# A change to a kernel

A Trainium2 kernel in Tile. Each change is traced through the code before it is run; then its result is given, and at the end why.

## The inputs

From the reference program:

~~~python
D_MODEL = 1024
BATCH = 1
SEQ = 2048
DEPTH = 1
CHUNK = 64
N_MIXERS = 3
PLE_DIM = 256
D_FF = 4 * D_MODEL
NORM_EPS = 1e-6
SSM_GROUP = 16
SSM_GROUPS = D_MODEL // SSM_GROUP
SSM_STATE = 64
DT_MIN = 1e-3
DT_MAX = 1e-1
CONV_WIDTH = 3
FOX_HEAD_DIM = 64
FOX_HEADS = D_MODEL // FOX_HEAD_DIM
Q_BLOCK = 128
N_SSM_LAYERS = len(range(0, DEPTH, N_MIXERS))
N_CONV_LAYERS = len(range(1, DEPTH, N_MIXERS))
N_FOX_LAYERS = len(range(2, DEPTH, N_MIXERS))
kernel_name = "interleaved_s5_shortconv_fox_trunk"
_drawn_inputs = setup_inputs
def setup_inputs(seed: int = 0) -> dict:
    key = jax.random.key(seed)
    ks = jax.random.split(key, 26)
    f32 = jnp.float32
    nrm = lambda k, shape, s: jax.random.normal(k, shape, f32) * s
    gain = lambda k, shape: 1.0 + 0.05 * jax.random.normal(k, shape, f32)
    ns, nc, nf = N_SSM_LAYERS, N_CONV_LAYERS, N_FOX_LAYERS
    G, P, H = SSM_GROUPS, SSM_STATE, SSM_GROUP
    lam_im_init = jnp.broadcast_to(jnp.arange(P, dtype=f32) * math.pi, (ns, G, P))
    return {
        "x": nrm(ks[0], (BATCH, SEQ, D_MODEL), 1.0),
        "p": nrm(ks[1], (DEPTH, BATCH, SEQ, PLE_DIM), 1.0),
        "norm_mix": gain(ks[2], (DEPTH, D_MODEL)),
        "norm_ffn": gain(ks[3], (DEPTH, D_MODEL)),
        "norm_ple": gain(ks[4], (DEPTH, D_MODEL)),
        "norm_final": gain(ks[5], (D_MODEL,)),
        "ssm_lam_re": -0.5 + 0.01 * jax.random.normal(ks[6], (ns, G, P), f32),
        "ssm_lam_im": lam_im_init + 0.01 * jax.random.normal(ks[7], (ns, G, P), f32),
        "ssm_log_dt": jax.random.uniform(ks[8], (ns, G), f32, math.log(DT_MIN), math.log(DT_MAX)),
        "ssm_b_re": nrm(ks[9], (ns, G, P, H), (2 * H) ** -0.5),
        "ssm_b_im": nrm(ks[10], (ns, G, P, H), (2 * H) ** -0.5),
        "ssm_c_re": nrm(ks[11], (ns, G, H, P), (2 * P) ** -0.5),
        "ssm_c_im": nrm(ks[12], (ns, G, H, P), (2 * P) ** -0.5),
        "ssm_d": nrm(ks[13], (ns, D_MODEL), 1.0),
        "ssm_w_glu": nrm(ks[14], (ns, D_MODEL, 2 * D_MODEL), D_MODEL ** -0.5),
        "conv_w_in": nrm(ks[15], (nc, D_MODEL, 3 * D_MODEL), D_MODEL ** -0.5),
        "conv_w": nrm(ks[16], (nc, CONV_WIDTH, D_MODEL), CONV_WIDTH ** -0.5),
        "conv_w_out": nrm(ks[17], (nc, D_MODEL, D_MODEL), D_MODEL ** -0.5),
        "fox_w_in": nrm(ks[18], (nf, D_MODEL, 3 * D_MODEL + FOX_HEADS), D_MODEL ** -0.5),
        "fox_b_f": 3.0 + 0.5 * jax.random.normal(ks[19], (nf, FOX_HEADS), f32),
        "fox_w_out": nrm(ks[20], (nf, D_MODEL, D_MODEL), D_MODEL ** -0.5),
        "mlp_w1": nrm(ks[21], (DEPTH, D_MODEL, D_FF), D_MODEL ** -0.5),
        "mlp_w2": nrm(ks[22], (DEPTH, D_FF, D_MODEL), D_FF ** -0.5),
        "ple_w": nrm(ks[23], (DEPTH, PLE_DIM, D_MODEL), PLE_DIM ** -0.5),
        "ple_gate_w": nrm(ks[24], (DEPTH, D_MODEL, D_MODEL), D_MODEL ** -0.5),
    }
def setup_inputs(seed=0):
    import zlib
    import numpy as np
    out = dict(_drawn_inputs(seed))
    spreads = {}
    factors = {'norm_mix': 2.73,
     'norm_ple': 26.102,
     'ssm_lam_re': 64.0,
     'ssm_log_dt': 2.669,
     'ssm_b_re': 10.042,
     'ssm_b_im': 9.838,
     'ssm_c_re': 3.74,
     'ssm_c_im': 10.011}
    for name, (base, spread) in spreads.items():
        noise = np.random.default_rng([zlib.crc32(name.encode()), seed]).standard_normal(out[name].shape)
        drawn = base * np.exp(spread * noise) if base else spread * noise
        out[name] = __import__('jax').numpy.asarray(drawn.astype(out[name].dtype))
    for name, factor in factors.items():
        out[name] = (out[name] * factor).astype(out[name].dtype)
    return out
~~~

## The kernel

This version passes the check below. Parts that the changes do not touch are left out, as marked.

~~~python
import math
from contextlib import ExitStack
import concourse.bass as bass
import concourse.tile as tile
from concourse import mybir
from concourse.masks import make_identity
from concourse._compat import with_exitstack
F32 = mybir.dt.float32
F32R = mybir.dt.float32r
I32 = mybir.dt.int32
AF = mybir.ActivationFunctionType
ALU = mybir.AluOpType
PSUM = bass.MemoryType.PSUM
DRAM = bass.MemoryType.DRAM
P = 128
L = 2048
D = 1024
G = 64
H = 16
S = 64
T = 8
C = 128
HALF = T * C
KT = D // P
DFF = 4 * D
PLE = 256
EPS = 1e-6
NOCT = 8
MAGIC = 12582912.0
SHARED = ("xl", "xn", "ym")
MANUAL = {mybir.EngineType.PE, mybir.EngineType.DVE, mybir.EngineType.Pool, mybir.EngineType.Activation}
# ... lines 32 to 55 left out
):
# ... lines 57 to 61 left out
    def tt(o, a, b, op):
        return dve.tensor_tensor(out=o, in0=a, in1=b, op=op)
    def mul(o, a, b):
        return tt(o, a, b, ALU.mult)
    def add(o, a, b):
        return tt(o, a, b, ALU.add)
    def sub(o, a, b):
        return tt(o, a, b, ALU.subtract)
    def ts(o, a, s1, op0, s2=None, op1=None):
        if s2 is None:
            return dve.tensor_scalar(out=o, in0=a, scalar1=s1, scalar2=None, op0=op0)
        return dve.tensor_scalar(out=o, in0=a, scalar1=s1, scalar2=s2, op0=op0, op1=op1)
    def stt(o, a, s, b, op0, op1):
        return dve.scalar_tensor_tensor(out=o, in0=a, scalar=s, in1=b, op0=op0, op1=op1)
    def f32(ap):
        return ap.bitcast(F32)
    const = ctx.enter_context(tc.tile_pool(name="const", bufs=1))
    small = ctx.enter_context(tc.tile_pool(name="small", bufs=2))
    actp = ctx.enter_context(tc.tile_pool(name="actp", bufs=32))
    ps_tp = ctx.enter_context(tc.tile_pool(name="ps_tp", bufs=2, space=PSUM))
    ps_s5 = ctx.enter_context(tc.tile_pool(name="ps_s5", bufs=2, space=PSUM))
    sums0 = ExitStack()
    ps_x = sums0.enter_context(tc.tile_pool(name="ps_x", bufs=2, space=PSUM))
    ps_mm = None
    wp = ctx.enter_context(tc.tile_pool(name="wp", bufs=11, side="right"))
    dram = ctx.enter_context(tc.tile_pool(name="dram", bufs=1, space=DRAM))
    w_d = dram.tile([NOCT, P, 8 * P], F32, name="w_d")
    v_d = dram.tile([NOCT, P, 8 * P], F32, name="v_d")
    k_d = dram.tile([G, H, 15 * H], F32, name="k_d")
    y_d = dram.tile([KT, P, T, C], F32, name="y_d")
    pp_d = dram.tile([2, T, P, D], F32, name="pp_d")
    ident = const.tile([P, P], F32, name="ident")
    make_identity(nc, ident)
    al = const.tile([P, 8, NOCT, 2, 2, 4], F32, name="al")
    carry = const.tile([P, 2, 32], F32, name="carry")
    dve.memset(carry, 0.0)
    g_ffn = const.tile([P, KT], F32, name="g_ffn")
    g_ple = const.tile([P, KT], F32, name="g_ple")
    def rstd_steps(ss, n, name, res):
        v = small.tile([P, T], F32, tag="rs_v", name=f"v_{name}")[:, :n]
        ts(v, ss, 1.0 / D, ALU.mult, EPS, ALU.add)
        yield
        h = small.tile([P, T], I32, tag="rs_h", name=f"h_{name}")[:, :n]
        ts(h, v.bitcast(I32), 1, ALU.logical_shift_right)
        yield
        hf = small.tile([P, T], F32, tag="rs_f", name=f"hf_{name}")[:, :n]
        dve.tensor_copy(out=hf, in_=h)
        yield
        yi = small.tile([P, T], I32, tag="rs_i", name=f"yi_{name}")[:, :n]
# ... lines 111 to 113 left out
        for k in range(3):
            q = small.tile([P, T], F32, tag="rs_q", name=f"q{k}_{name}")[:, :n]
# ... lines 116 to 119 left out
            y2 = small.tile([P, T], F32, tag=f"rs_y{k}", name=f"y{k}_{name}", bufs=4 if k == 2 else 2)[:, :n]
# ... lines 121 to 125 left out
    def rstd_of(ss, n, name):
        res = []
        for _ in rstd_steps(ss, n, name, res):
            pass
        return res[0]
    def stat_loads(hb):
        tiles = []
        for t in range(T):
            for k in range(2):
                tl = actp.tile([P, 512], F32, tag="act", name=f"xld_{hb}_{t}_{k}")
                sp.dma_start(out=tl, in_=xv[hb, :, t, k * 512:(k + 1) * 512])
                tiles.append((t, k, tl))
        return tiles
    def stat_squares(hb, tiles, ss=None):
        if ss is None:
            ss = small.tile([P, 2, T], F32, tag="ss", name=f"ss_{hb}", bufs=1)
        for t, k, tl in tiles:
            act.activation(tl, tl, AF.Square, accum_out=ss[:, k, t:t + 1])
        return ss
    def stat_steps(hb, ss, res):
        s1 = small.tile([P, T], F32, tag="s1", name=f"s1_{hb}")
        add(s1, ss[:, 0], ss[:, 1])
        yield
        yield from rstd_steps(s1[:, :], T, f"x{hb}", res)
    s5 = ExitStack()
    par = s5.enter_context(tc.tile_pool(name="par", bufs=1, side="right"))
    tmp = ExitStack()
    pr0 = tmp.enter_context(tc.tile_pool(name="pr0", bufs=1, side="right"))
    ldt = pr0.tile([P, G], F32, name="ldt")
    sp.dma_start(out=ldt, in_=log_dt[0].partition_broadcast(P))
    lamn = pr0.tile([G, 2, 2, S], F32, name="lamn")
# ... lines 157 to 159 left out
    bn = [pr0.tile([G, S, H], F32, name=f"bn{i}") for i in range(2)]
    cn = [pr0.tile([G, H, S], F32, name=f"cn{i}") for i in range(2)]
    gmix = pr0.tile([G, H], F32, name="gmix")
# ... lines 163 to 168 left out
    dn = pr0.tile([H, 2, 4, 32], F32, name="dn")
# ... lines 170 to 172 left out
    gn = pr0.tile([KT, 2, P], F32, name="gn")
# ... lines 174 to 176 left out
    sgn = pr0.tile([P, 1], F32, name="sgn")
    pool.memset(sgn[0:S], 1.0)
    pool.memset(sgn[S:P], -1.0)
    zpad = pr0.tile([P, KT, 7 * H], F32, name="zpad")
# ... lines 181 to 183 left out
    def ptile(name, shape=(P, G), dt=F32):
        return pr0.tile(list(shape), dt, name=name)
    startup = ExitStack()
    startup.enter_context(tc.manual_schedule(engines={mybir.EngineType.Activation}))
    tpl = ps_tp.tile([P, 2, G], F32, tag="tp", name="tp_lam")
# ... lines 189 to 194 left out
    z1 = par.tile([P, G + 1, H], F32, name="z1")
    z2 = par.tile([P, G, H], F32, name="z2")
    y1 = par.tile([P, G, H], F32, name="y1")
    y2 = par.tile([P, G, H], F32, name="y2")
    def turned(above, below, hh, nm, pool_=None, tag="s5"):
        if pool_ is None:
            ps = ps_x.tile([P, 2, 8, G], F32, tag="x", name=f"bc_{nm}_{hh}")[:, 0]
        else:
            ps = pool_.tile([P, 8, G], F32, tag=tag, name=f"bc_{nm}_{hh}")
        for h in range(8):
            for half, src in enumerate((above, below)):
                if half:
                    pe.matmul(ps[S:P, h], src(hh * 8 + h), ident[0:G, 0:G], start=True, stop=True)
                else:
                    pe.transpose(out=ps[0:S, h], in_=src(hh * 8 + h), identity=ident[0:G, 0:G])
        return ps[:, :].rearrange("p h g -> p g h")
# ... lines 211 to 239 left out
    th = ptile("th")
# ... lines 241 to 286 left out
    pw_r = par.tile([P, 9, G], F32, name="pw_r")
    pw_i = par.tile([P, 9, G], F32, name="pw_i")
# ... lines 289 to 319 left out
    zt = pr0.tile([P, G, H], F32, name="zt")
# ... lines 321 to 328 left out
    tps = ps_tp.tile([P, 64], F32, tag="tp", name="tp_small")
# ... lines 330 to 343 left out
    dg = par.tile([P, H, H], F32, name="dg")
# ... lines 345 to 349 left out
    for lo, n in ((1, 1), (2, 2), (4, 4)):
        q1 = pr0.tile([P, 4, G], F32, tag="q1", name=f"q1_{lo}", bufs=2)[:, :n]
        q2 = pr0.tile([P, 4, G], F32, tag="q2", name=f"q2_{lo}", bufs=2)[:, :n]
        q3 = pr0.tile([P, 4, G], F32, tag="q3", name=f"q3_{lo}", bufs=2)[:, :n]
        q4 = pr0.tile([P, 4, G], F32, tag="q4", name=f"q4_{lo}", bufs=2)[:, :n]
# ... lines 355 to 363 left out
    sq = small.tile([P, 2, NOCT, 4], F32, name="sq", bufs=1)
# ... lines 365 to 389 left out
    beside = []
    def tick(n=None):
        for _ in range(n or TICK):
            if beside:
                g = beside.pop(0)
                if next(g, StopIteration) is not StopIteration:
                    beside.append(g)
    W_DVE, V_DVE = (0, 1), (0, 2, 4, 6)
    TICK = 4
    class Octet:
        def __init__(self, o, hb, sb, nb, rstd, sink):
            self.o, self.hb, self.sb, self.nb, self.rstd, self.sink = o, hb, sb, nb, rstd, sink
            self.g0, self.nm = 8 * o, f"{hb}_{o}"
        def tile(self, name, shape, tag=None):
            tag = tag or name
            if self.hb == 0 and tag in SHARED:
                return wp.tile(list(shape), F32, tag="w", name=f"{name}_{self.nm}")
            return self.sb.tile(list(shape), F32, tag=tag, name=f"{name}_{self.nm}", bufs=self.nb.get(tag, 1))
        def load(self):
            self.xl = self.tile("xl", (P, T, P))
            sp.dma_start(out=self.xl, in_=xv[self.hb, :, :, self.o * P:(self.o + 1) * P])
        def norm(self, by_dve=False):
            o, xl = self.o, self.xl
            self.xn = self.tile("xn", (P, 8, T, H))
            for t in range(T):
                o_, i_, r_ = self.xn[:, :, t], xl[:, t].rearrange("p (g h) -> p g h", h=H), self.rstd[0][:, t:t + 1]
                if by_dve:
                    ts(o_, i_, r_, ALU.mult)
                else:
                    act.activation(o_, i_, AF.Copy, scale=r_)
            if self.hb:
                self.wm = self.tile("wm", (P, 8, P))
                sp.dma_start(out=self.wm[:].rearrange("p g m -> p (g m)"), in_=w_d[o])
        def turn(self):
            self.u = self.tile("u", (P, 8, C))
            for k in range(2):
                ps = ps_tp.tile([P, 4, C], F32, tag="tp", name=f"tpu_{self.nm}_{k}")
                for j in range(4):
                    pe.transpose(out=ps[:, j], in_=self.xn[:, 4 * k + j].rearrange("p t h -> p (t h)"),
                                 identity=ident)
                act.copy(self.u[:, 4 * k:4 * k + 4], ps)
        def powers(self, pw, sl):
            return pw[:, sl, self.g0:self.g0 + 8].rearrange("p k g -> p g k").unsqueeze(3).broadcast_to([P, 8, 8, H])
        def spread(self, z):
            return z[:, self.g0:self.g0 + 8].unsqueeze(2).broadcast_to([P, 8, 8, H])
        def outer(self, name, sl, za, zb, on_pool):
            eng = pool if on_pool else dve
            a_ = self.tile(name, (P, 8, 8, H))
            n = 4 if on_pool else 8
            for j in range(0, 8, n):
                js = slice(j, j + n)
                b_ = self.tile(f"{name}b{j}", (P, n, 8, H), tag="pa" if on_pool else "tm")
                for t, w, z in ((a_[:, js], pw_r, za), (b_, pw_i, zb)):
                    eng.tensor_tensor(out=t, in0=self.powers(w, sl)[:, js], in1=self.spread(z)[:, js], op=ALU.mult)
                    if not on_pool:
                        tick()
                eng.tensor_tensor(out=a_[:, js], in0=a_[:, js], in1=b_, op=ALU.add)
                if not on_pool:
                    tick()
            return a_
        def make_w(self):
            self.gm = self.outer("gm", slice(7, None, -1), z1, z2, self.o not in W_DVE)
        def turn_w(self):
            self.wm = self.gm[:].rearrange("p g s h -> p g (s h)")
            for k in range(2):
                ps = ps_tp.tile([P, 4, P], F32, tag="tp", name=f"tpw_{self.nm}_{k}")
                for j in range(4):
                    pe.transpose(out=ps[:, j], in_=self.gm[:, 4 * k + j].rearrange("p s h -> p (s h)"), identity=ident)
                act.copy(self.wm[:, 4 * k:4 * k + 4], ps)
            sp.dma_start(out=w_d[self.o], in_=self.wm.rearrange("p g m -> p (g m)"))
        def make_v(self):
            o, g0 = self.o, self.g0
            if self.hb:
                self.vm = self.tile("vm", (P, 8, 8, H))
                sp.dma_start(out=self.vm[:].rearrange("p g k h -> p (g k h)"), in_=v_d[o])
            else:
                self.vm = self.outer("vm", slice(1, 9), y1, y2, o not in V_DVE)
                sp.dma_start(out=v_d[o], in_=self.vm[:].rearrange("p g k h -> p (g k h)"))
        def make_k(self):
            o, g0 = self.o, self.g0
            if self.hb == 0:
                vm = self.vm
                kp = ps_s5.tile([P, 2, P], F32, tag="s5", name=f"kp_{self.nm}")
                for j in range(2):
                    for q in range(4):
                        g = g0 + 4 * j + q
                        lhs = z1[:, g:g + 2].rearrange("p g h -> p (g h)")
                        qs = slice(32 * q, 32 * q + 32)
                        pe.matmul(out=kp[qs, j, 0:H], lhsT=lhs, rhs=y1[:, g], start=True, stop=True,
                                  tile_position=(0, 32 * q))
                        pe.matmul(out=kp[qs, j, H:P], lhsT=lhs,
                                  rhs=vm[:, 4 * j + q, 0:7].rearrange("p k h -> p (k h)"), start=True, stop=True,
                                  tile_position=(0, 32 * q))
                kt = self.tile("kt", (P, 2, P))
                act.copy(kt, kp)
                self.kt = kt
        def place_k(self):
            o, g0 = self.o, self.g0
            if self.hb == 0:
                kt = self.kt
                add(kt[:, :, 0:H], kt[:, :, 0:H], dg[:, 2 * o:2 * o + 2])
                for q in range(4):
                    sp.dma_start(
                        out=k_d[g0:g0 + 8].rearrange("(j q) h r -> q h j r", q=4)[q, :, :, 7 * H:],
                        in_=kt[32 * q:32 * q + H])
            self.mm = self.tile("mm", (P, 8, P))
            for s in range(T):
                sp.dma_start(
                    out=self.mm[s * H:(s + 1) * H],
                    in_=k_d[g0:g0 + 8].rearrange("g h r -> h g r")[:, :, (7 - s) * H:(7 - s) * H + P])
        def sums(self):
            if self.hb == 0:
                self.xs = ps_x.tile([P, 2, 4, C], F32, tag="x", name=f"xs_{self.nm}")
                for i in range(4):
                    for c in range(2):
                        for e in range(2):
                            pe.matmul(self.xs[e * S:(e + 1) * S, c, i], self.wm[:, 2 * i + e, c * S:(c + 1) * S],
                                      self.u[:, 2 * i + e], start=True, stop=True)
                return
            self.xs = self.tile("xs", (P, 2, 4, C))
            for e in range(2):
                ps = ps_s5.tile([P, 4, C], F32, tag="s5", name=f"s{e}_{self.nm}")
                for i in range(4):
                    pe.matmul(out=ps[:, i], lhsT=self.wm[:, 2 * i + e], rhs=self.u[:, 2 * i + e], start=True, stop=True)
                for c in range(2):
                    act.copy(self.xs[e * S:(e + 1) * S, c], ps[c * S:(c + 1) * S])
        def scan(self):
            xs, o, i0 = self.xs, self.o, 4 * self.o
            tm = self.tile("tm", (P, 16 * (C // 2)))
            def amul(k, src, n):
                t_ = tm[:, :16 * n].rearrange("p (a n) -> p a n", n=n)
                a_ = al[:, k, o].rearrange("p a r i -> p (a r i)").unsqueeze(2).broadcast_to([P, 16, n])
                s_ = src.rearrange("p r i c -> p (r i) c").unsqueeze(1).broadcast_to([P, 2, 8, n])
                mul(t_, a_, s_)
                t4 = tm[:, :16 * n].rearrange("p (a r i n) -> p a r i n", a=2, r=2, i=4)
                return t4[:, 0], t4[:, 1, ::-1]
            for k in range(6 if self.hb else 7):
                l = 1 << k
                t1, t2 = amul(k, xs[:, :, :, l - 1::2 * l], C // (2 * l))
                yield
                dst = xs[:, :, :, 2 * l - 1::2 * l]
                add(dst, dst, t1)
                yield
                add(dst, dst, t2)
                yield
            cr = carry[:, :, i0:i0 + 4].unsqueeze(3)
            if self.hb == 0:
                for k in range(5, -1, -1):
                    l = 1 << k
                    t1, t2 = amul(k, xs[:, :, :, 2 * l - 1:C - 1:2 * l], C // (2 * l) - 1)
                    yield
                    dst = xs[:, :, :, 3 * l - 1::2 * l]
                    add(dst, dst, t1)
                    yield
                    add(dst, dst, t2)
                    yield
                return
            self.es = es = self.tile("es", (P, 2, 4, C))
            e0 = es[:, :, :, 0:1]
            pool.tensor_copy(out=e0, in_=cr)
            for k in range(6, -1, -1):
                l = 1 << k
                t1, t2 = amul(k, es[:, :, :, 0::2 * l], C // (2 * l))
                yield
                dst = es[:, :, :, l::2 * l]
                add(dst, t1, xs[:, :, :, l - 1::2 * l])
                yield
                add(dst, dst, t2)
                yield
        def stack(self, by_dve=0):
            xs = self.xs
            if self.hb:
                dd = xs[:].rearrange("p r i c -> p (r i c)").rearrange("p (i e c) -> p i e c", i=4, e=2)
            else:
                dd = self.tile("dd", (P, 4, 2, C))
                dve.memset(dd[:, :, :, 0:1], 0.0)
            n = 0
            for e in range(2):
                for c in range(2):
                    if self.hb:
                        act.copy(dd[c * S:(c + 1) * S, :, e], self.es[e * S:(e + 1) * S, c])
                        continue
                    n += 1
                    o_, i_ = dd[c * S:(c + 1) * S, :, e, 1:], xs[e * S:(e + 1) * S, c, :, 0:C - 1]
                    if n > 4 - by_dve:
                        dve.tensor_copy(out=o_, in_=i_)
                    else:
                        act.copy(o_, i_)
            if self.hb == 0:
                act.copy(carry[:, :, 4 * self.o:4 * self.o + 4].unsqueeze(3), xs[:, :, :, C - 1:C])
            self.dd = dd[:, :, :, :].rearrange("p i e c -> p (i e) c")
        def outs(self):
            self.ym = self.tile("ym", (P, T, P), tag="xn" if self.hb else "ym")
            for k in range(2):
                ps = ps_s5.tile([P, 4, T, H], F32, tag="s5", name=f"y_{self.nm}_{k}")
                for j in range(4):
                    gl = 4 * k + j
                    o_ = ps[:, j].rearrange("p t h -> p (t h)")
                    pe.matmul(out=o_, lhsT=self.dd[:, gl], rhs=self.vm[:, gl].rearrange("p k h -> p (k h)"),
                              start=True, stop=False)
                    pe.matmul(out=o_, lhsT=self.u[:, gl], rhs=self.mm[:, gl], start=False, stop=True)
                act.activation(self.ym[:, :, 64 * k:64 * k + 64].rearrange("p t (g h) -> p g t h", h=H), ps,
                               AF.Gelu_apprx_tanh)
        def back(self):
            for k in range(2):
                ps = ps_tp.tile([P, 4, C], F32, tag="tp", name=f"tpy_{self.nm}_{k}")
                for j in range(4):
                    pe.transpose(out=ps[:, j], in_=self.ym[:, 4 * k + j], identity=ident)
                self.sink(self.o, k, ps[:].rearrange("p t c -> p (t c)"))
        def outs_turned(self):
            ym = self.tile("ym", (P, 8, C), tag="xn")
            for k in range(2):
                ps = ps_mm.tile([P, 4, C], F32, tag="mm", name=f"y_{self.nm}_{k}")
# ... lines 603 to 609 left out
            for t in range(T):
                pool.dma_start(out=yv[t], in_=ym[t * H:(t + 1) * H])
    def together(gens, *at):
        gens, n, at = list(gens), 0, list(at)
        while gens:
            gens = [g for g in gens if next(g, StopIteration) is not StopIteration]
            n += 1
            while at and at[0][0] <= n:
                at.pop(0)[1]()
    ah, al_ = {}, {}
    def new_act(kt, th, nm):
        ah[kt, th] = actp.tile([P, 512], F32R, tag="act", name=f"ah_{nm}_{kt}_{th}")
        al_[kt, th] = actp.tile([P, 512], F32R, tag="act", name=f"al_{nm}_{kt}_{th}")
        return ah[kt, th], al_[kt, th]
    def split(h_, l_, src):
        act.copy(h_, src)
        sub(l_, src, f32(h_))
    lows = []
    def sink0(kt, th, ps):
        h_, l_ = new_act(kt, th, "y0")
        act.copy(h_, ps)
        lows.append(lambda: sub(l_[:], ps, f32(h_[:])))
    def low(n):
        for _ in range(min(n, len(lows))):
            lows.pop(0)()
    class Ple:
        wh, wl, raw = {}, {}, {}
        def __init__(self, hb, th):
            self.hb, self.th, self.nm = hb, th, f"{hb}_{th}"
            self.last = (hb, th) == (1, 1)
        @classmethod
        def load_weights(cls):
            for k in range(2):
                for dh in range(2):
                    cls.raw[k, dh] = actp.tile([P, 512], F32, tag="act", name=f"plw_{k}_{dh}")
                    sp.dma_start(out=cls.raw[k, dh], in_=ple_w[0, k * P:(k + 1) * P, dh * 512:(dh + 1) * 512])
        @classmethod
        def weights(cls):
            for i, raw in cls.raw.items():
                cls.wh[i] = actp.tile([P, 512], F32R, tag="act", name="plwh_%d_%d" % i)
                cls.wl[i] = actp.tile([P, 512], F32R, tag="act", name="plwl_%d_%d" % i)
                act.copy(cls.wh[i], raw)
        @classmethod
        def weights_rest(cls):
            for i, raw in cls.raw.items():
                pool.tensor_tensor(out=cls.wl[i], in0=raw, in1=f32(cls.wh[i][:]), op=ALU.subtract)
        def tiles(self, name, dt=F32):
            if self.last:
                t = wp.tile([P, 2, 512], dt, tag="w", name=f"{name}_{self.nm}")
                return [t[:, k] for k in range(2)]
            return [actp.tile([P, 512], dt, tag="act", name=f"{name}_{self.nm}_{k}")[:] for k in range(2)]
        def load(self):
            self.pl = [t.rearrange("p (a b) -> p a b", a=2) for t in self.tiles("pl")]
            for j in range(2):
                sp.dma_start(out=self.pl[j], in_=pv[self.hb, :, 4 * self.th + 2 * j:4 * self.th + 2 * j + 2])
        def turn(self, early=False):
            self.h = self.tiles("ph", F32R)
            self.ps = []
            for k in range(2):
                ps = (ps_s5 if early else ps_tp).tile([P, 4, C], F32, tag="s5" if early else "tp", name=f"tpp_{self.nm}_{k}")
                for t in range(4):
                    pe.transpose(out=ps[:, t], in_=self.pl[t // 2][:, t % 2, k * P:(k + 1) * P], identity=ident)
                pf = ps[:].rearrange("p t c -> p (t c)")
                act.copy(self.h[k], pf)
                self.ps.append(pf)
        def rest(self):
            self.lo = self.tiles("plo", F32R)
            for k in range(2):
                sub(self.lo[k], self.ps[k], f32(self.h[k]))
        def product(self, ts_):
            wh, wl = self.wh, self.wl
            for t in ts_:
                cs_ = slice(t * C, t * C + C)
                o_ = wp.tile([P, 2, 512], F32, tag="w", name=f"po_{self.nm}_{t}")
                for dh in range(2):
                    ps = ps_s5.tile([P, 512], F32, tag="s5", name=f"pp_{self.nm}_{t}_{dh}")
                    for k in range(2):
                        pe.matmul(out=ps, lhsT=self.h[k][:, cs_], rhs=wh[k, dh], start=k == 0, stop=False)
                        pe.matmul(out=ps, lhsT=self.h[k][:, cs_], rhs=wl[k, dh], start=False, stop=False)
                        pe.matmul(out=ps, lhsT=self.lo[k][:, cs_], rhs=wh[k, dh], start=False, stop=k == 1)
                    act.copy(o_[:, dh], ps)
                act.dma_start(out=pp_d[self.hb, 4 * self.th + t], in_=o_[:].rearrange("p a b -> p (a b)"))
    wv = w_glu[0].rearrange("(k q) (s m) -> k q s m", q=P, s=2)
    EARLY = 5
    early = {}
    def early_load():
        for k in range(0, EARLY, 2):
            raw = wp.tile([P, 2, 512], F32, tag="w", name=f"raw_e{k}")
            for i in range(min(2, EARLY - k)):
                sp.dma_start(out=raw[:, i].rearrange("p (a b) -> p a b", a=2), in_=wv[k + i, :, :, 0:256])
                early["raw", k + i] = raw[:, i]
    def early_high():
        for k in range(EARLY):
            w_ = wp.tile([P, 2, 512], F32R, tag="w", name=f"w_glu_0_0_{k}")
            act.copy(w_[:, 0], early["raw", k])
            early["w", k] = w_[:, 0], w_[:, 1]
    def early_low():
        for k in range(EARLY):
            h_, l_ = early["w", k]
            sub(l_, early["raw", k], f32(h_))
            yield
    def early_product(t, which):
        if ("ps", t) not in early:
            early["ps", t] = ps_mm.tile([P, 2, 256], F32, tag="mm", name=f"glu_0_0_{t}")
        pf = early["ps", t][:].rearrange("p s m -> p (s m)")
        cs_ = slice(t * C, t * C + C)
        for k in range(EARLY):
            wh, wl = early["w", k]
            for i in which:
                lhs = al_[k, 0] if i == 2 else ah[k, 0]
                pe.matmul(out=pf, lhsT=lhs[:, cs_], rhs=wl if i == 1 else wh, start=k == 0 and i == 0, stop=False)
    sp0 = s5.enter_context(tc.tile_pool(name="s5p", bufs=1, side="right"))
    nb0 = dict(u=4, vm=4, mm=2, dd=2, gm=3, tm=2, kt=2)
    NP = NOCT // 2
    PLAN0 = [
        (1, [("make_k", 0), ("make_k", 1), ("norm", 2), ("turn_w", 2), ("some", 1), ("fill", 1), ("norm", 3), ("make_v", 3), ("make_w", 4)]),
        (7, [("rest", 1), ("place_k", 0), ("place_k", 1), ("turn_w", 3), ("some", 1),
              ("turn", 2), ("turn", 3), ("load", 4), ("load", 5), ("some", 1)]),
    ]
    PLAN1 = [
        (1, [("outs", -2), ("outs", -1), ("make_k", 0), ("make_k", 1), ("norm", 2), ("some", 1),
             ("back", -2), ("turn_w", 2), ("norm", 3), ("some", 1), ("make_v", 3), ("make_w", 4)]),
        (22, [("low", 1)]), (24, [("low", 1), ("back", -1), ("place_k", 0), ("place_k", 1), ("some", 1), ("turn_w", 3)]),
        (32, [("low", 1)]), (33, [("low", 1), ("turn", 2), ("some", 1), ("turn", 3), ("fill", None),
                                  ("load", 4), ("load", 5), ("some", 1)]),
        (38, [("rest", None)]),
    ]
    PLAN2 = [
        (1, [("outs", -2), ("outs", -1), ("make_k", 0), ("make_k", 1), ("some", 1), ("square", 2), ("back", -2), ("some", 1), ("square", 2)]),
        (22, [("low", 1)]), (24, [("low", 1), ("back", -1), ("place_k", 0), ("place_k", 1), ("some", 1), ("square", 2)]),
        (32, [("low", 1)]), (33, [("low", 1), ("some", 1), ("square", 2)]),
    ]
    PLE_TURN = {0: (0, 1), 1: (2,), 2: (3,)}
    ples = [Ple(j // 2, j % 2) for j in range(4)]
    with tc.manual_schedule(engines=MANUAL):
        rs0, rs1, s1 = [], [], []
        octs = [Octet(o, 0, sp0, nb0, rs0, sink0) for o in range(NOCT)]
        pairs = [octs[2 * k:2 * k + 2] for k in range(NP)]
        def each(k, *names):
            if 0 <= k < NP:
                for name in names:
                    for q in pairs[k]:
                        getattr(q, name)()
        todo = []
        def some(n):
            for _ in range(min(n, len(todo))):
                q, t = todo.pop(0)
                q.product((t,))
        def do(what, i=None):
            if what == "some":
                some(i)
            elif what == "square":
                square(i)
            elif what == "low":
                low(i)
            elif what == "call":
                i()
            elif what == "fill":
                if i not in PLE_TURN[0]:
                    ples[i].load()
                ples[i].turn()
            elif what == "rest":
                ples[i].rest()
                todo.extend((ples[i], t) for t in range(4))
            else:
                getattr(octs[i], what)()
# ... lines 776 to 805 left out
        def late_squares():
            s1.append(small.tile([P, T], F32, tag="s1", name="s1_1"))
            for t in range(T):
                tl = wp.tile([P, D], F32, tag="w", name=f"xld_1_{t}")
                pool.dma_start(out=tl, in_=xv[1, :, t])
                act.activation(tl, tl, AF.Square, accum_out=s1[0][:, t:t + 1])
                yield
        squares = late_squares()
        def square(n=1):
            for _ in range(n):
                next(squares, None)
        for k in range(NP):
# ... lines 818 to 820 left out
            elif k < NP - 1:
                plan0 = PLAN1
            else:
                plan0 = PLAN2
            at = [(n, lambda w=w, i=i: do(w, a + i if w not in ("some", "square", "low", "call", "fill", "rest") else
                                          k + 1 if w in ("fill", "rest") and i is None else i))
                  for n, acts in plan0 for w, i in acts
                  if not (w in ("load", "make_w", "make_v") and a + i >= NOCT)]
            if k == NP - 1:
                at += [(25, early_load), (36, early_high)]
            together((q.scan() for q in pairs[k]), *sorted(at, key=lambda t: t[0]))
            octs[a].stack(2)
            if k < NP - 1:
                octs[a + 2].sums()
            octs[b].stack(2)
            if k < NP - 1:
                octs[a + 2].make_v()
                octs[a + 3].sums()
                if a + 5 < NOCT:
# ... lines 840 to 842 left out
        ps_mm = ctx.enter_context(tc.tile_pool(name="ps_mm", bufs=4, space=PSUM))
# ... lines 844 to 857 left out
    xp = ctx.enter_context(tc.tile_pool(name="xp", bufs=8, reuse_waits="tile"))
    rawp = ctx.enter_context(tc.tile_pool(name="rawp", bufs=5, side="right", reuse_waits="tile"))
    xt = {}
    def load_x(hb):
        for t in range(T):
            xt[hb, t] = xp.tile([P, D], F32, tag="x", name=f"x{hb}_{t}")
            sp.dma_start(out=xt[hb, t], in_=xv[hb, :, t])
    tmps, aps = [], []
    def tmp_tile(nm, n=512):
        pool_, width = tmps[-1]
        return pool_.tile([P, width], F32, tag="t", name=nm, bufs=3)[:, :n]
    def weight(srcs, nm, parts=None):
        raw = rawp.tile([P, 512], F32, tag="raw", name=f"raw_{nm}")
        w = 512 // len(srcs)
        for i, src in enumerate(srcs):
            sp.dma_start(out=raw[:, i * w:(i + 1) * w] if len(src.shape) == 2
                         else raw[:].rearrange("p (a b) -> p a b", a=src.shape[1]), in_=src)
        if parts is None:
            w_ = wp.tile([P, 2, 512], F32R, tag="w", name=f"w_{nm}")
            parts = w_[:, 0], w_[:, 1]
        split(*parts, raw)
        return parts
    def mm3(ps, lh, ll, rh, rl, first, last):
        pe.matmul(out=ps, lhsT=lh, rhs=rh, start=first, stop=False)
        pe.matmul(out=ps, lhsT=lh, rhs=rl, start=False, stop=False)
        pe.matmul(out=ps, lhsT=ll, rhs=rh, start=False, stop=last)
    def half_rstd(hb, th, nm):
        ss = small.tile([P, 2, 4], F32, tag="ss2", name=f"ss_{nm}")
        for t in range(4):
            for k in range(2):
                junk = tmp_tile(f"jk_{nm}_{t}_{k}")
                act.activation(junk, xt[hb, 4 * th + t][:, k * 512:(k + 1) * 512], AF.Square,
                               accum_out=ss[:, k, t:t + 1])
        s1 = small.tile([P, 4], F32, tag="ss1", name=f"s1_{nm}")
        add(s1, ss[:, 0], ss[:, 1])
        return rstd_of(s1[:, :], 4, nm)
    def transposed(hb, th, gain, nm, ks=range(KT)):
        for k in ks:
            ps = ps_tp.tile([P, 4, C], F32, tag="tp", name=f"tpx_{nm}_{k}_{th}")
            for t in range(4):
                pe.transpose(out=ps[:, t], in_=xt[hb, 4 * th + t][:, k * P:(k + 1) * P], identity=ident)
            h_, l_ = new_act(k, th, nm)
            pf = ps[:].rearrange("p t c -> p (t c)")
            act.activation(h_, pf, AF.Copy, scale=gain[:, k:k + 1])
            stt(l_, pf, gain[:, k:k + 1], f32(h_[:]), ALU.mult, ALU.subtract)
    AHEAD = {4: (0, 1), 5: (2, 3), 6: (4, 5), 7: (6, 7)}
    FIRST = 1
    def glu(hb, between, mid=lambda: None):
        def piece(blk, k):
            parts = None
            if hb and blk == 0 and k >= 3:
                parts = [aps[0].tile([P, 512], F32R, tag="at", name=f"w{c}_glu_{k}")[:] for c in range(2)]
            return weight([wv[k, :, :, blk * 256:blk * 256 + 256]], f"glu_{hb}_{blk}_{k}", parts)
        def finish_step(blk, t, ps):
            sg_ = tmp_tile(f"sg_{hb}_{blk}_{t}", 256)
            act.activation(sg_, ps[:, 1], AF.Tanh, scale=0.5)
            m_ = tmp_tile(f"gm_{hb}_{blk}_{t}", 256)
            stt(m_, sg_, 1.0, ps[:, 0], ALU.add, ALU.mult)
            xd = xt[hb, t][:, blk * 256:blk * 256 + 256]
            stt(xd, m_, 0.5, xd, ALU.mult, ALU.add)
# ... lines 918 to 922 left out
        def products(blk, t, upto):
            ps, done = begun.pop((blk, t), (None, 0))
            if ps is None:
                ps = ps_mm.tile([P, 2, 256], F32, tag="mm", name=f"glu_{hb}_{blk}_{t}")
            pf = ps[:].rearrange("p s m -> p (s m)")
            cs_ = slice((t % 4) * C, (t % 4) * C + C)
            for k in range(done, upto):
                mm3(pf, ah[k, t // 4][:, cs_], al_[k, t // 4][:, cs_], wt[k][0], wt[k][1], k == 0, k == KT - 1)
            begun[blk, t] = ps, upto
            return ps
# ... lines 933 to 944 left out
                def one():
                    if ks:
                        nxt.append(piece(blk + 1, ks.pop(0)))
# ... lines 948 to 954 left out
    def mlp(hb, ap_):
        transposed(hb, 1, g_ffn, f"f{hb}")
        rs2 = []
        NG = DFF // 256
        def scales():
            for th in range(2):
                r = half_rstd(hb, th, f"f{hb}_{th}")
                r2 = small.tile([P, 4], F32, tag="r2", name=f"r2_{hb}_{th}", bufs=4)
                mul(r2, r, r)
                rs2.append(r2)
        def up(g):
# ... lines 966 to 968 left out
            for th in range(2):
                for f in range(2):
                    ps = ps_mm.tile([P, 512], F32, tag="mm", name=f"up_{hb}_{g}_{f}_{th}")
# ... lines 972 to 975 left out
                    r = ap_.tile([P, 512], F32, tag="ra", name=f"r_{hb}_{g}_{f}_{th}", bufs=4)
                    act.activation(r, ps, AF.Relu)
                    a_ = ap_.tile([P, 512], F32, tag="ra", name=f"a_{hb}_{g}_{f}_{th}", bufs=4)
                    stt(a_, ps, 0.0, r, ALU.max, ALU.mult)
                    h_ = ap_.tile([P, 512], F32R, tag="at", name=f"ath_{hb}_{g}_{f}_{th}")
                    l_ = ap_.tile([P, 512], F32R, tag="at", name=f"atl_{hb}_{g}_{f}_{th}")
# ... lines 982 to 984 left out
        def down(g, at):
            wt = {(f, dh): weight([w2[0, g * 256 + f * P:g * 256 + (f + 1) * P, dh * 512:(dh + 1) * 512]],
                                  f"w2_{hb}_{g}_{f}_{dh}") for dh in range(2) for f in range(2)}
            for t in range(T):
                cs_ = slice((t % 4) * C, (t % 4) * C + C)
                for dh in range(2):
                    ps = ps_mm.tile([P, 512], F32, tag="mm", name=f"dn_{hb}_{g}_{t}_{dh}")
# ... lines 992 to 1004 left out
    def gate(hb, ap_):
        rs3 = []
        for th in range(2):
# ... lines 1008 to 1010 left out
            r2 = small.tile([P, 4], F32, tag="r2", name=f"r3_{hb}_{th}", bufs=4)
            ts(r2, r, 0.5, ALU.mult)
            rs3.append(r2)
        ss = small.tile([P, 3, T], F32, tag="ss3", name=f"ss_o{hb}")
        for dh in range(2):
            wt = [weight([gate_w[0, k * P:(k + 1) * P, dh * 512:(dh + 1) * 512]], f"gw_{hb}_{dh}_{k}")
                  for k in range(KT)]
            for t in range(T):
                cs_ = slice((t % 4) * C, (t % 4) * C + C)
                pp = ap_.tile([P, 512], F32, tag="at", name=f"ppl_{hb}_{dh}_{t}")
                sp.dma_start(out=pp, in_=pp_d[hb, t, :, dh * 512:(dh + 1) * 512])
                n = 2 if dh == 1 and t == T - 1 else 1
                for i in range(n):
                    sl = slice(i * 512 // n, (i + 1) * 512 // n)
                    ps = ps_mm.tile([P, 512 // n], F32, tag="mm", name=f"gt_{hb}_{dh}_{t}_{i}")
# ... lines 1026 to 1039 left out
    LAST = {1: 0, 3: 2, 5: 4, 7: 6}
    def finish(hb, t0, t1, ss):
        n = t1 - t0
        s1 = small.tile([P, 4], F32, tag="s13", name=f"s1_o{hb}_{t0}")[:, :n]
# ... lines 1044 to 1057 left out
    sp1 = sb1.enter_context(tc.tile_pool(name="s5q", bufs=1, reuse_waits="tile"))
# ... lines 1059 to 1062 left out
    EVERY = 4
    def scan_part(o, n, one):
        if not hasattr(o1[o], "gen"):
            o1[o].gen = o1[o].scan()
        for i in range(n):
            if next(o1[o].gen, StopIteration) is StopIteration:
                break
            if i % EVERY == EVERY - 1:
                one()
    for o in range(NOCT):
        b_ = 3 + 10 * o // 3
        for at_, ph_, what in ((b_ - 2, 1, "load"), (b_ - 1, 1, "norm"), (b_, 0, "turn"), (b_ + 1, 0, "sums"), (b_ + 1, 1, "make_v"),
                               (b_ + 1, 1, "place_k"), (b_ + 1, 1, 13), (b_ + 2, 1, 13), (b_ + 3, 1, 99),
                               (b_ + 3, 1, "stack"), (b_ + 5, 0, "outs_turned")):
            plan.setdefault((at_, ph_), []).append((o, what))
    step = [0]
    def mixer1(ph_, one=lambda: None):
        for o, what in sorted(plan.get((step[0], ph_), []), key=lambda a: a[1] != "norm"):
            if isinstance(what, int):
                scan_part(o, what, one)
            else:
                getattr(o1[o], what)()
        step[0] += ph_
# ... lines 1086 to 1090 left out
    tmps[-1] = ctx.enter_context(tc.tile_pool(name="tp_", bufs=3, reuse_waits="tile")), 512
    ap_ = ctx.enter_context(tc.tile_pool(name="ap_", bufs=16, reuse_waits="tile"))
    aps.append(ap_)
    g_fin = ap_.tile([P, D], F32, name="g_fin", bufs=1)
# ... lines 1095 to 1097 left out
    def load_y(th):
        for k in range(KT):
            raw = rawp.tile([P, 512], F32, tag="raw", name=f"raw_y_{k}_{th}")
            sp.dma_start(out=raw[:].rearrange("p (t c) -> p t c", c=C), in_=y_d[k][:, 4 * th:4 * th + 4])
            h_, l_ = new_act(k, th, "y1")
            split(h_[:], l_[:], raw)
    load_y(0)
    def rest_of_half():
        load_y(1)
        load_x(1)
# ... lines 1108 to 1110 left out
_INS = ['x', 'p', 'norm_mix', 'norm_ffn', 'norm_ple', 'norm_final', 'ssm_lam_re', 'ssm_lam_im',
        'ssm_log_dt', 'ssm_b_re', 'ssm_b_im', 'ssm_c_re', 'ssm_c_im', 'ssm_d', 'ssm_w_glu',
        'mlp_w1', 'mlp_w2', 'ple_w', 'ple_gate_w']
_OUTS = [((1, 2048, 1024), 'float32')]
def kernel(**inputs):
# ... lines 1116 to 1122 left out
    for name in _INS:
        a = _np.ascontiguousarray(inputs[name])
        arrays[f"in_{name}_dram"] = a
        args.append(nc.dram_tensor(f"in_{name}_dram", a.shape, _mybir.dt.from_np(a.dtype), kind="ExternalInput").ap())
    for i, (shape, dtype) in enumerate(_OUTS):
        dt = _mybir.dt.from_np(_np.dtype(dtype))
        args.append(nc.dram_tensor(f"out_{i}_dram", shape, dt, kind="ExternalOutput").ap())
# ... lines 1130 to 1134 left out
~~~

## The check

Each version is built for the chip and then run in the instruction-level simulator with its race detector on. The run must end, and the outputs must be finite and agree with the reference within bounds. A version can fail by a data race, a semaphore race, a deadlock, NaN or inf, wrong values, a read of memory that it has not written, or a refusal by the build. The simulator fills memory that was never written with NaN and refuses most reads of bytes that still belong to an earlier tile. Tile gives a tile its slot at its first write; tiles of one tag take their slots in the order in which the code first writes them, while other ready work may be reordered; a deadlock over slots is found when the kernel is built.

## Change 1, to the kernel above

~~~diff
--- before.py
+++ after.py
@@ -466,37 +466,41 @@
                 self.vm = self.outer("vm", slice(1, 9), y1, y2, o not in V_DVE)
                 sp.dma_start(out=v_d[o], in_=self.vm[:].rearrange("p g k h -> p (g k h)"))
         def make_k(self):
-            o, g0 = self.o, self.g0
-            if self.hb == 0:
-                vm = self.vm
-                kp = ps_s5.tile([P, 2, P], F32, tag="s5", name=f"kp_{self.nm}")
-                for j in range(2):
-                    for q in range(4):
-                        g = g0 + 4 * j + q
-                        lhs = z1[:, g:g + 2].rearrange("p g h -> p (g h)")
-                        qs = slice(32 * q, 32 * q + 32)
-                        pe.matmul(out=kp[qs, j, 0:H], lhsT=lhs, rhs=y1[:, g], start=True, stop=True,
-                                  tile_position=(0, 32 * q))
-                        pe.matmul(out=kp[qs, j, H:P], lhsT=lhs,
-                                  rhs=vm[:, 4 * j + q, 0:7].rearrange("p k h -> p (k h)"), start=True, stop=True,
-                                  tile_position=(0, 32 * q))
-                kt = self.tile("kt", (P, 2, P))
-                act.copy(kt, kp)
-                self.kt = kt
+            kp = ps_s5.tile([P, 2, P], F32, tag="s5", name=f"kp_{self.nm}")
+            for j in range(2):
+                for q in range(4):
+                    g = self.g0 + 4 * j + q
+                    lhs = z1[:, g:g + 2].rearrange("p g h -> p (g h)")
+                    qs = slice(32 * q, 32 * q + 32)
+                    pe.matmul(out=kp[qs, j, 0:H], lhsT=lhs, rhs=y1[:, g], start=True, stop=True,
+                              tile_position=(0, 32 * q))
+                    pe.matmul(out=kp[qs, j, H:P], lhsT=lhs,
+                              rhs=self.vm[:, 4 * j + q, 0:7].rearrange("p k h -> p (k h)"), start=True, stop=True,
+                              tile_position=(0, 32 * q))
+            if self.o % 2 == 0:
+                self.kt = self.sb.tile([P, 4, P], F32, tag="kt", name=f"kt_{self.nm}", bufs=1)
+            else:
+                self.kt = octs[self.o - 1].kt
+            jo = 2 * (self.o % 2)
+            act.copy(self.kt[:, jo:jo + 2], kp)
         def place_k(self):
             o, g0 = self.o, self.g0
             if self.hb == 0:
-                kt = self.kt
-                add(kt[:, :, 0:H], kt[:, :, 0:H], dg[:, 2 * o:2 * o + 2])
+                a, kt, g0, n = octs[o - 1], self.kt, self.g0 - 8, 16
+                add(kt[:, :, 0:H], kt[:, :, 0:H], dg[:, 2 * o - 2:2 * o + 2])
                 for q in range(4):
                     sp.dma_start(
-                        out=k_d[g0:g0 + 8].rearrange("(j q) h r -> q h j r", q=4)[q, :, :, 7 * H:],
+                        out=k_d[g0:g0 + 16].rearrange("(j q) h r -> q h j r", q=4)[q, :, :, 7 * H:],
                         in_=kt[32 * q:32 * q + H])
-            self.mm = self.tile("mm", (P, 8, P))
+                mm = self.sb.tile([P, 16, P], F32, tag="mm", name=f"mm_{self.nm}", bufs=1)
+                a.mm, self.mm = mm[:, 0:8], mm[:, 8:16]
+            else:
+                n = 8
+                mm = self.mm = self.tile("mm", (P, 8, P))
             for s in range(T):
                 sp.dma_start(
-                    out=self.mm[s * H:(s + 1) * H],
-                    in_=k_d[g0:g0 + 8].rearrange("g h r -> h g r")[:, :, (7 - s) * H:(7 - s) * H + P])
+                    out=mm[s * H:(s + 1) * H],
+                    in_=k_d[g0:g0 + n].rearrange("g h r -> h g r")[:, :, (7 - s) * H:(7 - s) * H + P])
         def sums(self):
             if self.hb == 0:
                 self.xs = ps_x.tile([P, 2, 4, C], F32, tag="x", name=f"xs_{self.nm}")
@@ -556,25 +560,25 @@
                 yield
                 add(dst, dst, t2)
                 yield
-        def stack(self, by_dve=0):
+        def stack(self):
             xs = self.xs
             if self.hb:
                 dd = xs[:].rearrange("p r i c -> p (r i c)").rearrange("p (i e c) -> p i e c", i=4, e=2)
             else:
                 dd = self.tile("dd", (P, 4, 2, C))
-                dve.memset(dd[:, :, :, 0:1], 0.0)
-            n = 0
             for e in range(2):
                 for c in range(2):
+                    cs_, es_ = slice(c * S, c * S + S), slice(e * S, e * S + S)
                     if self.hb:
-                        act.copy(dd[c * S:(c + 1) * S, :, e], self.es[e * S:(e + 1) * S, c])
-                        continue
-                    n += 1
-                    o_, i_ = dd[c * S:(c + 1) * S, :, e, 1:], xs[e * S:(e + 1) * S, c, :, 0:C - 1]
-                    if n > 4 - by_dve:
-                        dve.tensor_copy(out=o_, in_=i_)
+                        act.copy(dd[cs_, :, e], self.es[es_, c])
+                    elif c:
+                        if e == 0:
+                            dve.memset(dd[cs_, :, :, 0:1], 0.0)
+                        dve.tensor_copy(out=dd[cs_, :, e, 1:], in_=xs[es_, c, :, 0:C - 1])
                     else:
-                        act.copy(o_, i_)
+                        if e == 0:
+                            pool.memset(dd[cs_, :, :, 0:1], 0.0)
+                        act.copy(dd[cs_, :, e, 1:], xs[es_, c, :, 0:C - 1])
             if self.hb == 0:
                 act.copy(carry[:, :, 4 * self.o:4 * self.o + 4].unsqueeze(3), xs[:, :, :, C - 1:C])
             self.dd = dd[:, :, :, :].rearrange("p i e c -> p (i e) c")
@@ -688,7 +692,7 @@
                         pe.matmul(out=ps, lhsT=self.h[k][:, cs_], rhs=wl[k, dh], start=False, stop=False)
                         pe.matmul(out=ps, lhsT=self.lo[k][:, cs_], rhs=wh[k, dh], start=False, stop=k == 1)
                     act.copy(o_[:, dh], ps)
-                act.dma_start(out=pp_d[self.hb, 4 * self.th + t], in_=o_[:].rearrange("p a b -> p (a b)"))
+                pool.dma_start(out=pp_d[self.hb, 4 * self.th + t], in_=o_[:].rearrange("p a b -> p (a b)"))
     wv = w_glu[0].rearrange("(k q) (s m) -> k q s m", q=P, s=2)
     EARLY = 5
     early = {}
@@ -719,25 +723,28 @@
                 lhs = al_[k, 0] if i == 2 else ah[k, 0]
                 pe.matmul(out=pf, lhsT=lhs[:, cs_], rhs=wl if i == 1 else wh, start=k == 0 and i == 0, stop=False)
     sp0 = s5.enter_context(tc.tile_pool(name="s5p", bufs=1, side="right"))
-    nb0 = dict(u=4, vm=4, mm=2, dd=2, gm=3, tm=2, kt=2)
+    nb0 = dict(u=4, vm=4, dd=2, gm=3, tm=2)
     NP = NOCT // 2
     PLAN0 = [
-        (1, [("make_k", 0), ("make_k", 1), ("norm", 2), ("turn_w", 2), ("some", 1), ("fill", 1), ("norm", 3), ("make_v", 3), ("make_w", 4)]),
-        (7, [("rest", 1), ("place_k", 0), ("place_k", 1), ("turn_w", 3), ("some", 1),
+        (1, [("make_k", 0), ("make_k", 1), ("norm", 2), ("turn_w", 2), ("some", 1), ("fill", 1), ("norm", 3),
+             ("make_v", 3), ("make_w", 4), ("lpl", 2)]),
+        (9, [("rest", 1), ("place_k", 1), ("turn_w", 3), ("some", 1),
               ("turn", 2), ("turn", 3), ("load", 4), ("load", 5), ("some", 1)]),
     ]
     PLAN1 = [
         (1, [("outs", -2), ("outs", -1), ("make_k", 0), ("make_k", 1), ("norm", 2), ("some", 1),
              ("back", -2), ("turn_w", 2), ("norm", 3), ("some", 1), ("make_v", 3), ("make_w", 4)]),
-        (22, [("low", 1)]), (24, [("low", 1), ("back", -1), ("place_k", 0), ("place_k", 1), ("some", 1), ("turn_w", 3)]),
-        (32, [("low", 1)]), (33, [("low", 1), ("turn", 2), ("some", 1), ("turn", 3), ("fill", None),
+        (27, [("place_k", 1)]),
+        (30, [("low", 1)]), (31, [("low", 1), ("back", -1), ("turn_w", 3), ("some", 1)]),
+        (37, [("low", 1)]), (38, [("low", 1), ("turn", 2), ("turn", 3), ("fill", None), ("lpl", 3),
                                   ("load", 4), ("load", 5), ("some", 1)]),
-        (38, [("rest", None)]),
+        (39, [("rest", None)]),
     ]
     PLAN2 = [
         (1, [("outs", -2), ("outs", -1), ("make_k", 0), ("make_k", 1), ("some", 1), ("square", 2), ("back", -2), ("some", 1), ("square", 2)]),
-        (22, [("low", 1)]), (24, [("low", 1), ("back", -1), ("place_k", 0), ("place_k", 1), ("some", 1), ("square", 2)]),
-        (32, [("low", 1)]), (33, [("low", 1), ("some", 1), ("square", 2)]),
+        (27, [("place_k", 1)]),
+        (30, [("low", 1)]), (31, [("low", 1), ("back", -1), ("some", 1), ("square", 2)]),
+        (37, [("low", 1)]), (38, [("low", 1), ("some", 1), ("square", 2)]),
     ]
     PLE_TURN = {0: (0, 1), 1: (2,), 2: (3,)}
     ples = [Ple(j // 2, j % 2) for j in range(4)]
@@ -762,11 +769,10 @@
                 square(i)
             elif what == "low":
                 low(i)
-            elif what == "call":
-                i()
+            elif what == "lpl":
+                if i < len(ples) and not hasattr(ples[i], "pl"):
+                    ples[i].load()
             elif what == "fill":
-                if i not in PLE_TURN[0]:
-                    ples[i].load()
                 ples[i].turn()
             elif what == "rest":
                 ples[i].rest()
@@ -822,17 +828,17 @@
                 plan0 = PLAN1
             else:
                 plan0 = PLAN2
-            at = [(n, lambda w=w, i=i: do(w, a + i if w not in ("some", "square", "low", "call", "fill", "rest") else
+            at = [(n, lambda w=w, i=i: do(w, a + i if w not in ("some", "square", "low", "lpl", "fill", "rest") else
                                           k + 1 if w in ("fill", "rest") and i is None else i))
                   for n, acts in plan0 for w, i in acts
                   if not (w in ("load", "make_w", "make_v") and a + i >= NOCT)]
             if k == NP - 1:
                 at += [(25, early_load), (36, early_high)]
             together((q.scan() for q in pairs[k]), *sorted(at, key=lambda t: t[0]))
-            octs[a].stack(2)
+            octs[a].stack()
             if k < NP - 1:
                 octs[a + 2].sums()
-            octs[b].stack(2)
+            octs[b].stack()
             if k < NP - 1:
                 octs[a + 2].make_v()
                 octs[a + 3].sums()
~~~

### Trace

1. Hunks in order.
   - `make_k`: the `hb == 0` guard goes; `kt` becomes one [P,4,P] tile per pair, pool `s5p`, tag "kt", bufs=1, halves `jo:jo+2`.
   - `place_k`: for hb 0 it runs once per pair from the odd octet; `dg[:, 2*o-2:2*o+2]`, 16 groups of `k_d`, `mm` [P,16,P], bufs=1.
   - `stack`: copies split by `c`; column 0 is zeroed by Pool (partitions 0-63) and DVE (64-127).
   - `product`: the store to `pp_d` moves from Act to Pool.
   - `nb0`: `mm` and `kt` drop out.
   - PLANs: `place_k 0` is gone, `low`/`back`/`turn` come later, "lpl" is new, PLAN1 has fewer "some".
   - `do` and the `at` lambda: "lpl" replaces "call"; `fill` no longer loads.

2. Does anything call `make_k` with hb 1 now that the guard is gone? The mixer1 plan lists load, norm, turn, sums, make_v, place_k, scan counts, stack and outs_turned. No make_k is there. `octs` is a local of the enclosing function, bound before the plans run, so the closure finds it.

3. `kt` by numbers. o=0 gives jo=0 and writes kt[:,0:2]; o=1 takes `octs[0].kt`, jo=2, and writes kt[:,2:4]. At o=7, `dg[:, 12:16]` ends at dg's H=16. For o=1, g0 = 8-8 = 0; `"(j q) h r"` with q=4 makes j run 0..3, and kt index 2+j' holds group 8+4j'+q, which is 4(2+j')+q. Source kt[32q:32q+16] is [16,4,128]; destination is [16,4,128], since 15*16-112 = 128. The indices agree.

4. `mm` by numbers: out is [16,16,128], in is k_d[0:16] as h,g,r, [16,16,128]. `a.mm = mm[:, 0:8]` serves octet a. Only `outs` reads it, as `self.mm[:, gl]`. The hb 1 branch keeps n=8 and its own g0. Space: kt 2x1 KiB becomes 1x2 KiB, mm 2x4 KiB becomes 1x8 KiB; no growth.

5. Can one slot of kt or mm deadlock? Pair 1's first kt write is at step 1; pair 0's readers, the add and four stores, are traced at its step 9. Pair 1's mm is first written at step 27; pair 0's `outs` (-2, -1) are at step 1, earlier on PE. Pair 3 has the same order. Every release is earlier in code than the write that needs it.

6. `stack` coverage: for c=0 the Pool memset covers dd[0:64,:,:,0:1] for both e, and Act writes columns 1..127 for e=0,1; for c=1 DVE does both. All of dd is written. GPSIMD cannot touch PSUM, but its operand is dd in SBUF. DVE copies have one PSUM input and 4-byte elements.

7. PSUM collision? xs is [P,2,4,C], 4 KiB, so c=0 is one bank and c=1 the next. Act reads c=0, DVE c=1: different banks. The PSUM page of the Trainium skill makes even two readers collide on a bank and quadrant; here they differ. The carry copy by Act reads both banks, where same-bank accesses of two engines are serialized by the tile dependencies.

8. Pool now waits inside `some`. PLAN1 step 1: `back -2` takes both "tp" slots until lows at 30 and 31, so `turn_w 2` stalls PE, then the second product, then Pool's store, then Pool's `make_v 3` and `make_w 4`. Does DVE before step 31 need Pool? Scan at hb 0 reads xs, al and tm; `place_k` at 27 needs the kt copies, which Act has before `back -2`. The lows need h_ copies, also before turn_w. vm(a+3) and gm(a+4) are first used later. No cycle.

9. Later tp users: `back -1` at 31 follows two lows; `turn_w 3` waits for lows at 37 and 38; turns and fill follow. `rest` at 39: does it fire? Scan yields (7+6)*3 = 39 times, so n=39 occurs, and n=40 ends the loop. Yes.

10. "lpl". Pair 0 loads ples[2]; pair 1 at 38 fills i=2 (k+1), then loads ples[3]; pair 2 fills 3, and its lpl 3 is skipped by `hasattr`. No class attribute `pl` exists. Each pl is loaded before its turn, with 0 and 1 as before by left-out lines.

11. Count of products. `rest` adds 4 for each of four Ples: 16. Printed "some" before: 3+5+5+4 = 17. After: PLAN0 3, PLAN1 2+1+1 = 4 twice, PLAN2 4: 15. If the left-out lines run none, the t=3 product of ples[3] is missing, pp_d[1,7] is never written, and `gate` reads it. The start of the schedule (776-805), the end of the pair loop (840-842) and 844-857 are left out; a call there would cover it. The printed lines do not decide this.

12. Would a late drain deadlock actp? By pair 3 step 31 there are 6 octets x 4 = 24 ah/al tiles plus 8 weight tiles = 32, exactly bufs=32. ples[2] h/lo must be gone: its last product is the first some of step 1, before `back -2`. Good. back(6) needs weight tiles released, so any leftover product must be traced early enough. Again only left-out lines could tell.

13. wp slots in pair 3: some and square at 38 now come after `early_high` at 36. Live: raw 3, w_glu 5, ples[3] ph and plo 2 = 10 of 11. At 36 ym of octet 5 is released by `back -1` at 31. The product tile takes the eleventh slot and is stored by Pool; xld 6 and xld 7 follow on the same Pool queue; Act squares each. Squares total 8, as needed. Tight but it moves.

14. Pool DMA of pp_d has equal dtypes and its later read by `gate` goes through a tracked DRAM tile, so the change of queue opens no race.

15. Weighing: geometry, banks and slots close. The riskiest change is the loss of one "some" per PLAN1 pair; step 11 leaves one product depending on unseen lines, with an unwritten pp_d row or a slot deadlock if nothing early enough covers it. The riskiest new access, the shared single `mm`, is closed by `("outs", -2), ("outs", -1)` at step 1 against `(27, [("place_k", 1)])`. No printed line proves a failure, so the forecast leans to a pass.

Verdict before the run: it passes the check (chance of passing: 66 in 100).

### Result

The version produced NaN or inf.

~~~text
NonfiniteError: pp_d_82 has 65536 nan elements, 100%
~~~

## Trying a fix

Step 11 found it. The 65536 NaN elements equal one 128 x 512 load of `pp_d` in `gate`, likely row [1,7]. PLAN1 can regain one `("some", 1)`: put after `("turn", 2)` at 38, its old place, it avoids the eleven crowded `wp` slots of PLAN2.

~~~diff
--- before.py
+++ after.py
@@ -737,5 +737,5 @@
         (27, [("place_k", 1)]),
         (30, [("low", 1)]), (31, [("low", 1), ("back", -1), ("turn_w", 3), ("some", 1)]),
-        (37, [("low", 1)]), (38, [("low", 1), ("turn", 2), ("turn", 3), ("fill", None), ("lpl", 3),
+        (37, [("low", 1)]), (38, [("low", 1), ("turn", 2), ("some", 1), ("turn", 3), ("fill", None), ("lpl", 3),
                                   ("load", 4), ("load", 5), ("some", 1)]),
         (39, [("rest", None)]),
~~~

The pairs now run 3, 5, 4 and 4 products, all 16; the fifth `some` of pair 2 finds `todo` empty. Pair 3 keeps four products, so its `wp` count stays, and `actp` tiles of `ples[1]` and `ples[2]` are freed earlier. The new product needs two "s5" turns and one `wp` slot in pair 1, which has room. A fault hidden behind the NaN, such as a wrong value, remains the main risk. Chance of passing: 88 in 100.

The patched version passed the check.

The run confirms the count: with one more `("some", 1)` in PLAN1 every `pp_d` row that `gate` loads is written. It does not name the missing row, and the patched version was not run on a chip. The forecast's 3, 5, 4 and 4 rest on left-out lines that queue the entries of `ples[0]`. The patch cures the fault and gives up only PLAN1's shorter `some` list; `("some", 2)` in place of the `("some", 1)` after `("load", 5)` would restore the same count (not run).

## Why change 1 failed

A queue that only its plan entries drain needs as many effective pops as pushes. Before the change the plans offered 3+5+5+4 = 17 pops for 16 entries. One of them, the last of pair 2, found `todo` empty, because `("rest", None)` came later, so there was no margin. Change 1 leaves 3+4+4+4 = 15 pops, so one product is never issued and its row of `pp_d` stays unwritten. On a chip the product is absent from the program too, and `gate` would load whatever that DRAM held (not run).

The trace in hindsight. Step 11 counted correctly but closed with "The printed lines do not decide this", and step 15 turned that into "No printed line proves a failure". Both allowed for some other drain of `todo` in unseen lines. The printed lines spoke against it: the old plans covered every entry by themselves, so the passing kernel needed no other drain, and the change added none.

Step 12 narrowed it further: 24 activation tiles plus 8 weight tiles fill `bufs=32`, so a leftover product would have to be traced early enough. A shortfall of exactly one, caused by an edit to the very entries that do the work, should have outweighed an unseen call. The slot and order findings in steps 5, 8, 12 and 13 are not contradicted; the patched version passes with those placements, apart from one more product at step 38 of PLAN1.

To carry over. When an edit moves or drops entries of a plan that drains a work queue, count pushes against the pops that find an entry, before and after. If the old plan covered every push, the new one falls short and the edit adds no other drain, forecast the unwritten output.
